# A change to a kernel

A Trainium2 kernel in raw Bass. Each change is traced through the code before it is run; then its result is given, and at the end why.

## The inputs

From the reference program:

~~~python
D_MODEL = 1024
BATCH = 1
SEQ = 256
DEPTH = 1
DEC_BATCH = 8
DEC_SEQ = 1
PAST_LEN = 2048
PAGE_SIZE = 128
N_BRANCH = 4
BR_WIDTH = D_MODEL // 2
N_GROUPS = 4
GROUP_CH = BR_WIDTH // N_GROUPS
CHUNK = 128
CONV_B_WIDTH = 3
POOL_WINDOWS = (2, 4, 8, 16)
POOL_STATE = max(POOL_WINDOWS) - 1
CONF_WIDTH = 31
N_EXPERTS = 64
TOP_K = 8
N_EXPERT_GROUPS = 8
TOPK_GROUPS = 4
D_EXPERT = D_MODEL // 4
D_SHARED = D_EXPERT
ROUTED_SCALE = 2.5
EPS = 1e-6
A_COLS = 2 * BR_WIDTH
B_COLS = 3 * BR_WIDTH
C_COLS = BR_WIDTH
D_COLS = 2 * BR_WIDTH
G_COLS = N_BRANCH * D_MODEL
IN_COLS = A_COLS + B_COLS + C_COLS + D_COLS + G_COLS
IN_SPLITS = (A_COLS, A_COLS + B_COLS, A_COLS + B_COLS + C_COLS, A_COLS + B_COLS + C_COLS + D_COLS)
kernel_name = "hybrid_gated_conv_pool_chunkmlp_moe_decoder_step"
~~~

The reference program's inputs, by name, type and shape:

~~~text
x_prompt: float32 [1, 256, 1024]
x_sample: float32 [8, 1, 1024]
state_conv: float32 [1, 8, 2, 512]
state_pool: float32 [1, 8, 15, 512]
state_conf: float32 [1, 8, 30, 512]
c_prompt: float32 [1, 1024]
c_sample: float32 [8, 1024]
ada_w: float32 [1, 1024, 6144]
ada_b: float32 [1, 6144]
norm1_g: float32 [1, 1024]
norm2_g: float32 [1, 1024]
w_in: float32 [1, 1024, 8192]
sgu_ln_g: float32 [1, 512]
sgu_ln_b: float32 [1, 512]
sgu_w: float32 [1, 4, 128, 128]
sgu_b: float32 [1, 4, 128]
conv_w: float32 [1, 3, 512]
pool_w: float32 [1, 4, 128, 128]
pool_scale: float32 [1, 512]
conf_w: float32 [1, 31, 512]
conf_b: float32 [1, 512]
conf_ln_g: float32 [1, 512]
conf_ln_b: float32 [1, 512]
w_branch: float32 [1, 4, 512, 1024]
w_out: float32 [1, 1024, 1024]
router_w: float32 [1, 1024, 64]
router_bias: float32 [1, 64]
e_gate: float32 [1, 64, 1024, 256]
e_up: float32 [1, 64, 1024, 256]
e_down: float32 [1, 64, 256, 1024]
s_gate: float32 [1, 1024, 256]
s_up: float32 [1, 1024, 256]
s_down: float32 [1, 256, 1024]
final_g: float32 [1024]
~~~

## The kernel

This version passes the check below. Parts that the changes do not touch are left out, as marked.

~~~python
from contextlib import ExitStack
import numpy as np
import concourse.bass as bass
from concourse import mybir
F32 = mybir.dt.float32
F32R = mybir.dt.float32r
I32 = mybir.dt.int32
BF16 = mybir.dt.bfloat16
ALU = mybir.AluOpType
ACT = mybir.ActivationFunctionType
AX = mybir.AxisListType
P = 128
D = 1024
KT = D // P
BR = D // 2
CT = BR // P
SEQ = 256
NS = 8
TOK = SEQ + NS
TILES = [(0, P), (P, P), (2 * P, NS)]
NC_ROWS = NS + 1
# ... lines 22 to 25 left out
FE = D // 4
EPS = 1e-6
ROUTED_SCALE = 2.5
BLK = 512
UNIT = BLK // 2
ADA_TILE = 32
ADA_COLS = BLK // 4
# ... lines 33 to 42 left out
FIRST_BRANCH = SPLIT_AT["win", 8 + 2 * BR_ORDER[0], 0]
PER_BRANCH = 6
# ... lines 45 to 50 left out
def jobs_of_mixer():
# ... lines 52 to 54 left out
    for kind, j in BLOCKS:
# ... lines 56 to 68 left out
        elif kind == "win":
# ... lines 70 to 77 left out
        elif kind == "br":
# ... lines 79 to 108 left out
ROUNDS = -(-TOK // CAP)
UNROLL = 4
NPARAM = 8
HALF = CAP // 2
# ... lines 113 to 118 stand in the diff
def bass_decoder_step(nc, x_prompt, x_sample, state_conv, state_pool, state_conf, c_prompt, c_sample,
                      ada_w, ada_b, norm1_g, norm2_g, w_in, sgu_ln_g, sgu_ln_b, sgu_w, sgu_b,
                      conv_w, pool_w, pool_scale, conf_w, conf_b, conf_ln_g, conf_ln_b,
                      w_branch, w_out, router_w, router_bias, e_gate, e_up, e_down,
# ... lines 123 to 125 left out
    with ExitStack() as ctx:
        def sb(name, shape, dt=F32):
            return ctx.enter_context(nc.sbuf_tensor(name, shape, dt))
        twins = {}
        def sb_twin(name, shape):
            t = sb(name, shape)
            at = nc.sbuf_base - 4 * int(np.prod(shape[1:]))
            twins[name] = nc.alloc_sbuf_tensor_at(name + "_r", shape, F32R, offset=at)
            return t
        def as_r(ap):
            return bass.AP(tensor=twins[ap.tensor.name], offset=ap.offset, ap=ap.ap)
        def sem(name):
            return ctx.enter_context(nc.semaphore(name))
        psum = ctx.enter_context(nc.psum_tensor("psum", [P, NBANK, 512], F32))
        wexp = sb_twin("wexp", [P, UNROLL, SLOTF])
# ... lines 141 to 144 left out
        def take(n):
            at = used[0]
            used[0] += n
            assert used[0] <= 2 * SLOTF
            return early[:, at:at + n]
# ... lines 150 to 158 left out
        convH = take(CT * NS * HC).rearrange("p (c s h) -> p c s h", c=CT, h=HC)
        poolH = take(CT * NS * HP).rearrange("p (c s h) -> p c s h", c=CT, h=HP)
        confH = take(CT * NS * HF).rearrange("p (c s h) -> p c s h", c=CT, h=HF)
# ... lines 162 to 168 stand in the diff
        AT_V = CT * TOK
        AT_LN, AT_SGU = AT_V + 3 * BR, AT_V + 5 * BR
        dcv = mid[:, 0:CT * TOK].rearrange("p (c t) -> p c t", c=CT)
        v_sb = mid[:, AT_V:AT_LN].rearrange("p (t c) -> p t c", t=3)
        lnv = mid[:, AT_LN:AT_SGU].rearrange("p (a c) -> p a c", a=2)
        sgub, poolw, wsT = [mid[:, AT_SGU + n * BR:AT_SGU + (n + 1) * BR].rearrange("p (g q) -> p g q", g=CT) for n in range(3)]
        crow = mid[0:NC_ROWS, 0:D]
# ... lines 176 to 181 stand in the diff
        rtb = sb("rtb", [P, NE])
        cT = sb("cT", [P, KT, NC_ROWS])
        prm = sb("prm", [P, CT, NPROW])
        S1 = sb("S1", [P, KT, NC_ROWS])
        G1 = sb("G1", [P, KT, NC_ROWS])
# ... lines 187 to 192 left out
        sel8 = sb("sel8", [NC_ROWS, P])
# ... lines 194 to 232 left out
        y_rows = mT[:, :, :].rearrange("p k t -> p (k t)")[:, 0:2 * D].rearrange("p (b d) -> p b d", b=2)
        xg = [xn[:, 0, :], xn[:, 1, :], xn[:, 2, :], bc[:, 2, :]]
        used[0] = 0
# ... lines 236 to 242 stand in the diff
        posm_job = in_mid(3 * NE).rearrange("p (t e) -> p t e", t=3)
        tab_job = in_mid(3 * NE * LISTC // 2).bitcast(BF16).rearrange("p (t e c) -> p t e c", t=3, c=LISTC)
        oh_job = in_mid(3 * P).bitcast(BF16).rearrange("p (b t c) -> p b t c", b=2, t=3)
# ... lines 246 to 256 left out
        squares = early[:, AT_CGP:AT_CGP + D]
# ... lines 258 to 264 left out
        sh_part = mTf[:, 1056:1056 + D].rearrange("p (h n) -> p h n", h=2)
# ... lines 266 to 271 left out
        names = """cnt_ready ld_c ya_ready v_stored sh_load ld_mod2 consts tables_zero x2_sq
                   sh_down_load h2_stored up_done down_done shared_done x_xt x_w even_load moe_done
                   fin_ready out_done pool_chain ld_stage wg_masked states_done w_hi w_lo h2_ready
                   lst_ready xt_done dma_may_go scatter_row_ready ys_act ys_dve x2_ready
                   ld_fin x_idx x_gat x_y x_sc even_taken fin_samples st_stored c_silu
                   x_norm h_split v_ready ws_ready ld_param pooled_ready g2_rows dconv_ready sq_ready
                   y_split m_split sel_ready oh_ready list_done shared_taken act_ready
# ... lines 279 to 285 stand in the diff
        scattered = [sem(f"scattered{b}") for b in range(2)]
        gu_full = [sem(f"gu_full{s}") for s in range(UNROLL)]
        down_full = [sem(f"down_full{s}") for s in range(UNROLL)]
        def col(c, r, n=P):
# ... lines 290 to 294 left out
        def free(ins, name):
            return ins.then_inc(bank_free[bank_of(name)[0]], 1)
# ... lines 297 to 299 left out
        def rows_of(i, t, n, a, b):
            return mod[0:n, i * D + a:i * D + b] if t == 2 else bc[0:n, i, a:b]
        def need(eng, sem_, value):
            if not isinstance(value, int) or value > 0:
                eng.wait_ge(sem_, value)
        def unit_source(kind, j, h):
# ... lines 306 to 308 left out
            at = j * BLK + h * UNIT
            return w[0, :, at:at + UNIT].rearrange("(k p) n -> p k n", p=P)
# ... lines 311 to 314 left out
        def low(u, q):
            view = unit_view(u)
            n = view.shape[2] // 2
            return view[:, :, q * n:(q + 1) * n]
# ... lines 319 to 327 left out
            eng.wait_ge(ring_full[i % RING], 16 * (i // RING + 1))
        w_gu = [wexp[:, s, 0:4096].rearrange("p (a k f) -> p k a f", a=2, k=KT) for s in range(UNROLL)]
        w_dn = [wexp[:, s, 4096:6144].rearrange("p (j n) -> p j n", j=2) for s in range(UNROLL)]
        def is_large(i, j):
# ... lines 332 to 337 stand in the diff
        fin_y = wexp[:, 1, :].rearrange("p (a t d) -> p a t d", a=2, t=3)
        def extra_passes(eng, step):
            eng.wait_ge(S["cnt_ready"], 1)
            longest = eng.value_load(cnt_i[0:1, 0:1], min_val=0, max_val=TOK)
# ... lines 342 to 347 left out
        def _(sp):
            sp.dma_start(crow[0:NS], c_sample).then_inc(S["ld_c"], 16)
            sp.dma_start(crow[NS:NC_ROWS], c_prompt).then_inc(S["ld_c"], 16)
# ... lines 351 to 355 left out
            def load_parameters():
                await_full(sp, ("modT", 3))
                load(mod[:, :], ada_b[0:1, 2 * D:].to_broadcast([NC_ROWS, 4 * D]), "ld_mod2")
# ... lines 359 to 371 left out
                load(bc[0:NC_ROWS, 2, :], norm2_g.to_broadcast([NC_ROWS, D]), "ld_param")
            for j in range(4):
                load_ada(j)
            for i, u in enumerate(SPLIT):
# ... lines 376 to 382 left out
                n, at = divmod(i - FIRST_BRANCH, PER_BRANCH)
                if i >= FIRST_BRANCH:
                    if (n, at) == (0, 3):
# ... lines 386 to 389 left out
                    if 0 < n < 4 and at == 2:
                        await_full(sp, ("ada", 3 + 2 * n))
                        load_ada(4 + 2 * n)
                    if n < 4 and at == 5:
# ... lines 394 to 406 left out
            def rows_of_expert(view, e):
                return view[e] if isinstance(e, int) else view[bass.ds(e, 1)].rearrange("e p n -> (e p) n")
            def expert_of(i, j):
                if isinstance(i, int) and i == 0:
                    return j
                at = UNROLL * i + j
                entry = order_i[0:1, at:at + 1] if isinstance(i, int) else order_i[0:1, bass.ds(at, 1)]
                return sp.value_load(entry, min_val=0, max_val=NE - 1)
            def load_gate_up(e, s):
                sp.dma_start(wexp[:, s, 0:2048], rows_of_expert(gate_v, e)).then_inc(gu_full[s], 16)
                sp.dma_start(wexp[:, s, 2048:4096], rows_of_expert(up_v, e)).then_inc(gu_full[s], 16)
# ... lines 418 to 428 left out
            def reload(i, s):
                n = UNROLL * i + s
                e = expert_of(i, s)
                sp.wait_ge(S["up_done"], n - 3)
                load_gate_up(e, s)
                pi, ps = (i if s else i - 1), (s - 1) % UNROLL
                if isinstance(pi, int) and pi == 0:
                    return
                before = expert_of(pi, ps)
                sp.wait_ge(S["down_done"], 2 * (n - 4))
                load_down(before, ps)
            sp.wait_ge(S["order_ready"], 1)
# ... lines 441 to 451 left out
            def extra(r, e, n):
                sp.wait_ge(S["x_xt"], n + 1)
                for at, view in ((0, gate_v), (2048, up_v), (4096, down_v)):
                    sp.dma_start(wexp[:, 0, at:at + 2048], view[bass.ds(e, 1)].rearrange("e p n -> (e p) n")).then_inc(S["x_w"], 16)
# ... lines 456 to 471 left out
        def _(pool):
            n_chain = [0]
            def link(ins):
                n_chain[0] += 1
                ins.then_inc(S["pool_chain"], 1)
# ... lines 477 to 527 left out
            def gather(i, j):
# ... lines 529 to 531 left out
                pool.sem_inc(S["dma_may_go"], 1)
# ... lines 533 to 536 left out
            def scatter(i, j):
# ... lines 538 to 542 left out
                pool.sem_inc(S["dma_may_go"], 1)
# ... lines 544 to 551 left out
            g.dma_start(fing, final_g.rearrange("(a d) -> a d", a=1).to_broadcast([P, D])).then_inc(S["ld_fin"], 16)
# ... lines 553 to 567 left out
            def extra(r, e, n):
                pool.wait_ge(S["x_idx"], n + 1)
                pool.sem_inc(S["dma_may_go"], 1)
# ... lines 571 to 574 left out
                pool.sem_inc(S["dma_may_go"], 1)
# ... lines 576 to 580 left out
            pool.sem_inc(S["moe_done"], 1)
# ... lines 582 to 590 left out
        def _(pe):
# ... lines 592 to 596 left out
            def full(ins, name):
                ins.then_inc(bank_full[bank_of(name)[0]], 1)
            def parts(kind, j, h, q=None):
# ... lines 600 to 603 left out
                return (as_r(high_room(u).rearrange("p (q k n) -> p k q n", q=2, k=KT)),
                        as_r(unit_view(u).rearrange("p k (q n) -> p k q n", q=2)))
            def mm3(out, a, b, start, stop):
                for x, y in ((0, 0), (0, 1), (1, 0)):
                    last = mm(out, a[x], b[y], start=start and x == y == 0, stop=stop and x == 1)
                return last
# ... lines 610 to 614 left out
            for k in range(KT):
                last = turn(out[:, k * NC_ROWS:(k + 1) * NC_ROWS], crow[:, k * P:(k + 1) * P], NC_ROWS)
            full(last, "cT")
            def ada(j):
# ... lines 619 to 622 left out
                for k in range(KT):
                    for q in range(4):
                        last = mm(out[q * ADA_TILE:q * ADA_TILE + NC_ROWS, 0:ADA_COLS], cT[:, k, :], w[:, k, q * ADA_COLS:(q + 1) * ADA_COLS],
                                  start=(k == 0), stop=(k == KT - 1), tile_position=(0, q * ADA_TILE))
                full(last, ("ada", j))
            def turn_mod(j):
                await_freed(pe, ("ada", j))
                out = claim(("modT", j))
                for c in range(CT):
                    last = turn(out[:, c * NC_ROWS:(c + 1) * NC_ROWS], mod[:, (CT * j + c) * P:(CT * j + c + 1) * P], NC_ROWS)
# ... lines 633 to 638 left out
            pe.wait_ge(S["ld_prow"], 7 * 16)
# ... lines 640 to 652 left out
            def spread(i):
                for h in range(2):
                    out = claim(("bc", i, h))
                    at = i * D + h * BLK
                    full(mm(out, sel8[:, :], mod[:, at:at + BLK], start=True, stop=True), ("bc", i, h))
            def columns(j, names):
                for c, name in enumerate(names):
                    w = parts("win", j, c // 2, c % 2)
                    out = claim(name)
                    for k in range(KT):
                        if (j, c) == (1, 0):
                            pe.wait_ge(S["h_split"], k + 1)
                        last = mm3(out[:, 0:TOK], [x[:, k, :] for x in w], [as_r(hT_hi[:, k, :]), as_r(hT[:, k, :])],
                                   start=(k == 0), stop=(k == KT - 1))
                    full(last, name)
            def state(name, made_of, src, at, n):
                await_freed(pe, made_of)
                out = claim(name)
                for c in range(CT):
                    last = turn(out[0:n, c * P:(c + 1) * P], src[:, c, at:at + n], P)
# ... lines 673 to 712 left out
            for n, k in enumerate(BR_ORDER):
# ... lines 714 to 729 left out
                for d in range(KT):
# ... lines 731 to 734 left out
                    at = d % 2 * P
                    for c in range(CT):
                        last = mm3(out[:, 0:TOK], [x[:, c, at:at + P] for x in w], [as_r(y_hi[:, c, :]), as_r(ybr[:, k, c, :])],
# ... lines 738 to 744 left out
            def turn_h(t):
                t0, n = TILES[t]
                pe.wait_ge(S["h2_ready"], MIX_ORDER.index(t) + 1)
                for h in range(2):
                    out = claim(("h2T", t, h))
                    for k in range(4 * h, 4 * h + 4):
                        last = turn(out[:, (k % 4) * n:(k % 4 + 1) * n], xn[0:n, t, k:D:KT], n)
                    full(last, ("h2T", t, h))
            for t, j in MIX_JOBS:
                t0, n = TILES[t]
                out = claim(("mix", t, j))
                for h in range(2):
                    w = parts("out", j, h)
                    for k in range(KT):
                        if (t, j, h) == (2, 0, 0):
                            pe.wait_ge(S["m_split"], k + 1)
                        last = mm3(out[0:n, h * UNIT:(h + 1) * UNIT].rearrange("p (q n) -> p q n", q=2), [as_r(m_hi[:, k, t0:t0 + n]), as_r(mT[:, k, t0:t0 + n])],
# ... lines 762 to 777 left out
            def shared_product(name, a, j):
                out = claim((name, j))
                for k in range(KT):
                    last = mm(out[:, 0:TOK], sh_gu[:, k, a, j:FE:2], hT[:, k, :], start=(k == 0), stop=(k == KT - 1))
# ... lines 782 to 794 left out
            def token_list(i, j):
# ... lines 796 to 799 left out
                sorted_ = not (isinstance(i, int) and i == 0)
                hot, c = (oh_job, LISTC) if sorted_ else (oh, 2)
                for t in range(3):
                    rhs = (tab_job if sorted_ else tab)[:, t, :, :].rearrange("p e c -> p (e c)")
                    rhs = rhs[:, c * e:c * e + c] if isinstance(e, int) else rhs[:, bass.ds(c * e, c)]
# ... lines 805 to 826 left out
            def turn_rows(i, j):
                e = UNROLL * i + j
                pe.wait_ge(gathered[j], 16 * (i + 1))
                need(pe, S["xgt_act"], e)
                need(pe, S["xgt_dve"], e)
                for k in range(KT):
                    n = P if k == 0 else rows_used(i, j)
                    last = turn(psum[:, 5 + k // 4, (k % 4) * P:(k % 4) * P + n], xg[j][0:n, k:D:KT], n)
                last.then_inc(S["xt_done"], 1)
            def up(i, j, ks):
                e = UNROLL * i + j
                x, w = xgT[j % 2], w_gu[j]
                if ks[0] == 0:
                    pe.wait_ge(S["xgt_act"], e + 1)
                    pe.wait_ge(S["xgt_dve"], e + 1)
# ... lines 842 to 848 stand in the diff
                        last = mm(psum[0:HALF, j % 2, 0:FE], x[:, k, 0:HALF], w[:, k, 1], start=(k == 0), stop=(k == KT - 1), tile_position=(0, 0))
                if ks[-1] == KT - 1:
                    last.then_inc(S["up_done"], 1)
            def turn_act(i, j):
                e = UNROLL * i + j
                pe.wait_ge(S["act_ready"], e + 1)
                need(pe, S["actT_ready"], e)
                for h in range(2):
                    n = P if h == 0 else rows_used(i, j)
                    last = turn(psum[:, 2, h * P:h * P + n], act[0:n, j % 2, h:FE:2], n)
                last.then_inc(S["tact_done"], 1)
            def down(i, j):
                e = UNROLL * i + j
                a, w = actT[:, j % 2], w_dn[j]
                pe.wait_ge(S["actT_ready"], e + 1)
                pe.wait_ge(down_full[j], 16 * (i + 1))
                if isinstance(e, int) and e == 0:
                    pe.wait_ge(S["shared_taken"], 6)
                need(pe, S["ys_act"], e)
                if is_large(i, j):
# ... lines 869 to 882 left out
            def turn_for_sort():
                pe.wait_ge(S["sort_in"], 1)
                for t in range(3):
                    last = turn(psum[:, 2, t * P:(t + 1) * P], slot_gate[:, t].rearrange("p a e -> p (a e)"), P)
                last.then_inc(S["sort_turned"], 1)
            def sort():
                pe.wait_ge(S["sort_back"], 1)
                pe.wait_ge(S["sort_rank"], 1)
                for t in range(3):
                    mm(psum[:, 2, t * P:(t + 1) * P], slot_gate_T[:, t, :], to_job[:].rearrange("p a e -> p (a e)"), start=True, stop=True)
                mm(psum[:, 2, 3 * P:3 * P + NE], expert[:, :], to_job[:, 0, :], start=True, stop=True).then_inc(S["sort_out"], 1)
            def body(i, first=False, last=False):
                for j in range(UNROLL):
# ... lines 896 to 898 left out
                    if prev:
                        if first and j == 1:
                            pe.wait_ge(S["job_ready"], 1)
# ... lines 902 to 923 left out
            def extra(r, e, n):
# ... lines 925 to 930 left out
                for k in range(KT):
                    last = turn(psum[:, 5 + k // 4, (k % 4) * P:(k % 4 + 1) * P], xg[0][:, k:D:KT], P)
# ... lines 933 to 935 left out
                for k in range(KT):
                    last = mm(psum[:, 0, :], xgT[0][:, k, :], w_gu[0][:, k], start=(k == 0), stop=(k == KT - 1))
                last.then_inc(S["x_gu"], 1)
                pe.wait_ge(S["x_act"], n + 1)
                for h in range(2):
                    last = turn(psum[:, 2, h * P:(h + 1) * P], act[:, 0, h:FE:2], P)
# ... lines 942 to 949 left out
        def _(ac):
            n_chain = [0]
            def link(ins):
                n_chain[0] += 1
                ins.then_inc(S["act_chain"], 1)
# ... lines 955 to 957 left out
            F = nc.scalar.activation
            load(x_sb[:, 0:2, :], x_prompt[0].rearrange("(t p) d -> p t d", p=P), "ld_x")
            load(x_sb[0:NS, 2, :], x_sample[:, 0, :], "ld_x")
            load(mod[:, 0:2 * D], ada_b[0:1, 0:2 * D].to_broadcast([NC_ROWS, 2 * D]), "ld_mod")
            ac.wait_ge(S["ld_c"], 32)
            F(crow[:, :], crow[:, :], ACT.Silu).then_inc(S["c_silu"], 1)
            load(prow[R_CONFW:R_CONFW + 31], conf_w[0], "ld_prow")
            load(prow[R_CONVW:R_CONVW + 3], conv_w[0], "ld_prow")
            for r, p in ((R_CONFB, conf_b), (R_CLNG, conf_ln_g), (R_CLNB, conf_ln_b), (R_PSC, pool_scale)):
                load(prow[r:r + 1], p, "ld_prow")
            load(prow[R_N1G:R_N1G + 2], norm1_g.rearrange("a (r c) -> (a r) c", r=2), "ld_prow")
            def row_norm(src_sem, value, done):
                ac.wait_ge(src_sem, value)
                for t, (t0, n) in enumerate(TILES):
                    last = F(xn[0:n, t, :], x_sb[0:n, t, :], ACT.Square, accum_out=st[0:n, t, 0:1])
                link(last)
                F(st[:, :, 1], st[:, :, 0], ACT.Sqrt, scale=1.0 / D, bias=epsc[:, 0:1]).then_inc(done, 1)
# ... lines 975 to 977 left out
            def split_until(end):
                for m in range(n_split[0], min(end, 2 * len(SPLIT))):
# ... lines 980 to 984 left out
                    elif u == ("out", 0, 1):
                        await_full(ac, ("pr", 1, KT - 1))
                    elif m < AHEAD:
# ... lines 988 to 991 left out
                    F(as_r(high(u, q)), low(u, q), ACT.Copy).then_inc(S["w_hi"], 1)
# ... lines 993 to 995 left out
            def h_high(k):
                ac.wait_ge(S["h_prompt"], k + 1)
                ac.wait_ge(S["h_ready"], k + 1)
                F(as_r(hT_hi[:, k, :]), hT[:, k, :], ACT.Copy).then_inc(S["h_hi"], 1)
            for half in range(2):
                ac.wait_ge(S["g1_ready"], half + 1)
                for k in range(4 * half, 4 * half + 4):
                    b = await_full(ac, ("hT", k))
                    F(hT[:, k, 0:SEQ], b[:, 0:SEQ], ACT.Identity, scale=G1[:, k, NS:NC_ROWS], bias=S1[:, k, NS:NC_ROWS]).then_inc(S["h_prompt"], 1)
# ... lines 1005 to 1010 left out
            def z_out(j, func, dst, reader):
                for c in range(CT):
# ... lines 1013 to 1016 left out
                    free(F(dst(c), b[:, 0:TOK], func), ("z", j, c))
            def state_rows(name, rows, h, prompt, sample):
                b = await_full(ac, name)
                free(F(rows[0:h + NS, :], b[0:h + NS, :], ACT.Copy), name)
# ... lines 1021 to 1025 left out
            for c in range(CT):
                while_pe_on("win", 6, c // 2, c % 2)
                if c == 1:
                    ac.wait_ge(S["v_mean"], 1)
                    F(st[:, :, 6], st[:, :, 5], ACT.Sqrt, bias=epsc[:, 0:1]).then_inc(S["v_std"], 1)
            state_rows("st_conf", st_conf, HF, conf_p, conf_s)
            z_out(3, ACT.Copy, lambda c: tmpT[:, c, :], 6)
# ... lines 1033 to 1037 left out
            z_out(5, ACT.Copy, lambda c: zcP[:, c, HP:], None)
# ... lines 1039 to 1042 left out
            def spread_out(i):
                for h in range(2):
# ... lines 1045 to 1047 left out
                    free(F(bc[:, i, h * BLK:(h + 1) * BLK], b[:, :], ACT.Copy), ("bc", i, h))
            def split_y(n, k):
# ... lines 1050 to 1055 left out
                elif k != 2:
                    ac.wait_ge(S["ya_ready" if k == 0 else "yd_ready"], CT)
                F(as_r(y_hi), ybr[:, k], ACT.Copy).then_inc(S["y_hi_ready"], 1)
            def merged_high(q):
                ac.wait_ge(S["mrg_ready"], q + 1)
                F(as_r(m_hi[:, 2 * q:2 * q + 2, :]), mT[:, 2 * q:2 * q + 2, :], ACT.Copy).then_inc(S["m_hi_ready"], 1)
            for n, k in enumerate(BR_ORDER):
                if n < 3:
                    split_y(n, k)
                else:
                    await_freed(ac, "cmean")
                    F(tmpT[:, :, :], dcv[:, :, :], ACT.Square).then_inc(S["sq_ready"], 1)
                if n:
                    spread_out(n - 1)
                for d in range(KT):
# ... lines 1071 to 1074 left out
                    free(F(sg[:, d, :], b[:, 0:TOK], ACT.Sigmoid), ("zg", k, d))
                    if n == 3 and d == 3:
                        b = await_full(ac, "cvar")
                        free(F(stat[:, 0, :], b[:, 0:TOK], ACT.Sqrt, bias=epsc[:, 0:1]), "cvar")
                    if n == 3 and d == 5:
                        ac.wait_ge(S["dn_ready"], 1)
                        for c in range(CT):
                            F(ybr[:, 3, c, :], dcv[:, c, :], ACT.Silu, scale=col(c, R_CLNG), bias=col(c, R_CLNB)).then_inc(S["yd_ready"], 1)
# ... lines 1083 to 1089 left out
            def h2_out(t):
                t0, n = TILES[t]
                for h in range(2):
                    b = await_full(ac, ("h2T", t, h))
                    free(F(hT[:, 4 * h:4 * h + 4, t0:t0 + n], b[:, 0:4 * n].rearrange("p (k c) -> p k c", k=4), ACT.Copy), ("h2T", t, h))
            for m, t in enumerate(MIX_ORDER):
                t0, n = TILES[t]
                ac.wait_ge(S["x2_ready"], X2_AT[t])
                link(F(squares[0:n, :], x_sb[0:n, t, :], ACT.Square, accum_out=st[0:n, t, 0:1]))
                F(st[0:n, t, 1:2], st[0:n, t, 0:1], ACT.Sqrt, scale=1.0 / D, bias=epsc[0:n, 0:1]).then_inc(S["x2_sq"], 1)
# ... lines 1100 to 1103 left out
            for t, (t0, n) in enumerate(TILES):
                last = F(sc[0:n, t, :], b[0:n, t * NE:(t + 1) * NE], ACT.Sigmoid)
            free(last, "logit")
            spread_out(3)
            for j in range(2):
                b = await_full(ac, ("shared_gate", j))
                free(F(sh_silu[:, j, :], b[:, 0:TOK], ACT.Silu), ("shared_gate", j))
            def rows_out(i, j):
                e = UNROLL * i + j
# ... lines 1113 to 1118 stand in the diff
                n = rows_used(i, j)
                ac.wait_ge(S["tact_done"], e + 1)
                need(ac, S["down_done"], 2 * e - 2)
                F(actT[:, j % 2, :, 0:n], psum[:, 2, 0:2 * P].rearrange("p (h c) -> p h c", h=2)[:, :, 0:n], ACT.Copy).then_inc(S["actT_ready"], 1)
            def gate_out(i, j):
                e = UNROLL * i + j
                n = rows_used(i, j)
                ac.wait_ge(S["up_done"], e + 1)
                need(ac, S["act_ready"], e - 1)
                F(silu[0:n, j % 2, :], psum[CAP - n:CAP, j % 2, 0:FE] if n < CAP else psum[:, j % 2, 0:FE], ACT.Silu).then_inc(S["silu_ready"], 1)
            def y_out(i, j):
                e = UNROLL * i + j
                n = rows_used(i, j)
# ... lines 1132 to 1148 stand in the diff
            body(1)
            body(2)
            with ac.Fori(3, NE // UNROLL - 1) as i:
# ... lines 1152 to 1155 left out
            def extra(r, e, n):
                ac.wait_ge(S["x_gu"], n + 1)
                F(silu[:, 0, :], psum[:, 0, 0:FE], ACT.Silu).then_inc(S["x_silu"], 1)
                ac.wait_ge(S["x_tact"], n + 1)
                F(actT[:, 0], psum[:, 2, 0:2 * P].rearrange("p (h c) -> p h c", h=2), ACT.Copy).then_inc(S["x_actT"], 1)
            F(sqrt_first[:], epsc[:], ACT.Sqrt)
            extra_passes(ac, extra)
            for t, (t0, n) in enumerate(TILES):
                if t == 2:
                    ac.wait_ge(S["fin_samples"], 1)
                else:
                    ac.wait_ge(S["fin_red"], t + 1)
                link(F(xn[0:n, t, :], x_sb[0:n, t, :], ACT.Square, accum_out=st[0:n, t, 0:1]))
                F(st[0:n, t, 1:2], st[0:n, t, 0:1], ACT.Sqrt, scale=1.0 / D, bias=epsc[0:n, 0:1]).then_inc(S["fin_sq"], 1)
        @block.vector
        def _(ve):
            n_chain = [0]
            V = nc.vector
            def mark(ins):
                n_chain[0] += 1
                ins.then_inc(S["dve_chain"], 1)
                return n_chain[0]
            def link(ins):
                ve.wait_ge(S["dve_chain"], mark(ins))
# ... lines 1180 to 1195 left out
            free(V.tensor_copy(cT[:].rearrange("p k r -> p (k r)"), b[:, 0:KT * NC_ROWS]), "cT")
            n_low = [0]
            def lows_until(end):
                for m in range(n_low[0], min(end, 2 * len(SPLIT))):
                    u, q = SPLIT[m // 2], m % 2
                    ve.wait_ge(S["w_hi"], m + 1)
                    V.tensor_tensor(as_r(low(u, q)), low(u, q), as_r(high(u, q)).bitcast(F32), ALU.subtract).then_inc(S["w_lo"], 1)
# ... lines 1203 to 1205 left out
            def ada_out(j):
                b = await_full(ve, ("ada", j))
                for q in range(4):
                    at = (j if j < 4 else j - 4) * BLK + q * ADA_COLS
                    last = V.tensor_tensor(mod[:, at:at + ADA_COLS], b[q * ADA_TILE:q * ADA_TILE + NC_ROWS, 0:ADA_COLS], mod[:, at:at + ADA_COLS], ALU.add)
                free(last, ("ada", j))
            def shift_out(j):
                b = await_full(ve, ("modT", j))
                free(V.tensor_copy(S1[:, CT * j:CT * (j + 1), :].rearrange("p k r -> p (k r)"), b[:, 0:CT * NC_ROWS]), ("modT", j))
            def gain_out(j):
                b = await_full(ve, ("modT", j))
                gain = prm[:, :, R_N1G + j - 2:R_N1G + j - 1].to_broadcast([P, CT, NC_ROWS])
                ins = V.scalar_tensor_tensor(G1[:, CT * (j - 2):CT * (j - 1), :], b[:, 0:CT * NC_ROWS].rearrange("p (c r) -> p c r", c=CT), 1.0, gain,
                                             ALU.add, ALU.mult)
                free(ins, ("modT", j))
                await_freed(ve, ("modT", j))
                ve.sem_inc(S["g1_ready"], 1)
            def h_low(k):
                ve.wait_ge(S["h_hi"], k + 1)
                V.tensor_tensor(as_r(hT[:, k, :]), hT[:, k, :], as_r(hT_hi[:, k, :]).bitcast(F32), ALU.subtract).then_inc(S["h_split"], 1)
# ... lines 1226 to 1231 left out
            ve.wait_ge(S["ld_mod"], 16)
# ... lines 1233 to 1263 left out
            def v_scaled(t):
                n = TILES[t][1]
                free(V.tensor_scalar(v_sb[0:n, t, :], psum[0:n, bank_of(("vt", t))[0], :], st[0:n, t, 4:5], st[0:n, t, 7:8], ALU.subtract, ALU.mult), ("vt", t))
# ... lines 1267 to 1276 left out
            def short_taps(h):
                for c in range(CT):
# ... lines 1279 to 1283 left out
                    else:
                        ve.wait_ge(S["dve_chain"], short[c])
                        V.scalar_tensor_tensor(ybr[:, 1, c, 0:SEQ], cgP[:, c, h:h + SEQ], w, ybr[:, 1, c, 0:SEQ], ALU.mult, ALU.add)
                        short[c] = mark(V.scalar_tensor_tensor(ybr[:, 1, c, SEQ:], past, w, ybr[:, 1, c, SEQ:], ALU.mult, ALU.add))
            def pooled(c):
# ... lines 1289 to 1297 left out
                V.scalar_tensor_tensor(ybr[:, 2, c, win - 1:SEQ], src[:, HP + win - 1:HP + SEQ], 1.0 / win, own[:, win - 1:], ALU.mult, ALU.subtract)
                link(V.tensor_tensor(src[:, HP:HP + win - 1], src[:, HP:HP + win - 1], rc[:, 0:win - 1], ALU.mult))
                V.tensor_tensor(ybr[:, 2, c, 0:win - 1], src[:, HP:HP + win - 1], own[:, 0:win - 1], ALU.subtract)
# ... lines 1301 to 1307 left out
                V.scalar_tensor_tensor(ybr[:, 2, c, SEQ:], part, 1.0 / win, new, ALU.mult, ALU.subtract).then_inc(S["pooled_ready"], 1)
            taps = [0] * CT
            def conf_taps(h):
                for c in range(CT):
# ... lines 1312 to 1314 left out
                    else:
                        ve.wait_ge(S["dve_chain"], taps[c])
# ... lines 1317 to 1366 left out
            for c in range(CT):
                b = await_full(ve, ("z", 2, c))
                ve.wait_ge(S["dve_chain"], short[c])
# ... lines 1370 to 1388 left out
            def merged_low(q):
                d = 2 * q
                ve.wait_ge(S["m_hi_ready"], q + 1)
                V.tensor_tensor(as_r(mT[:, d:d + 2, :]), mT[:, d:d + 2, :], as_r(m_hi[:, d:d + 2, :]).bitcast(F32), ALU.subtract).then_inc(S["m_split"], 2)
# ... lines 1393 to 1397 left out
            for n, k in enumerate(BR_ORDER):
                if n == 3:
                    b = await_full(ve, "cmean")
                    free(V.tensor_tensor(dcv[:, :, :], dcv[:, :, :], b[:, 0:TOK].unsqueeze(1).to_broadcast([P, CT, TOK]), ALU.subtract), "cmean")
# ... lines 1402 to 1417 left out
                if n == 2:
                    ve.wait_ge(S["dve_chain"], n_chain[0])
                    ve.sem_inc(S["dconv_ready"], 1)
                ve.wait_ge(S["y_hi_ready"], n + 1)
                V.tensor_tensor(as_r(ybr[:, k]), ybr[:, k], as_r(y_hi).bitcast(F32), ALU.subtract).then_inc(S["y_split"], 1)
                for d in range(KT):
# ... lines 1424 to 1427 left out
                    if d == 3:
                        ada_out(5 + 2 * n)
                        if n == 2:
                            await_freed(ve, ("ada", 9))
                            V.scalar_tensor_tensor(mod[:, 2 * D:3 * D], mod[:, 2 * D:3 * D], 1.0, bc[0:NC_ROWS, 2, :], ALU.add, ALU.mult).then_inc(S["g2_rows"], 1)
                    if d % 2 == 0:
                        continue
                    if n:
                        await_freed(ve, ("pr", k, d))
                        ins = V.tensor_tensor(mT[:, d - 1:d + 1, :], mT[:, d - 1:d + 1, :], sg[:, d - 1:d + 1, :], ALU.add)
                        ins.then_inc(S["mrg_ready"] if n == 3 else S["sg_used"], 1)
# ... lines 1439 to 1443 left out
                if 0 < n < 3:
                    ve.wait_ge(S["sg_used"], n * KT // 2)
            assert next_tap[0] == HF + 1
# ... lines 1447 to 1450 left out
            for t, j in MIX_JOBS:
# ... lines 1452 to 1461 left out
                mark(V.tensor_tensor(xn[0:n, t, :], x_sb[0:n, t, :], rows_of(2, t, n, 0, D), ALU.mult))
                ve.wait_ge(S["x2_sq"], m + 1)
                link(V.reciprocal(st[0:n, t, 2:3], st[0:n, t, 1:2]))
                V.scalar_tensor_tensor(xn[0:n, t, :], xn[0:n, t, :], st[0:n, t, 2:3], rows_of(1, t, n, 0, D), ALU.mult, ALU.add).then_inc(S["h2_ready"], 1)
# ... lines 1466 to 1509 left out
            def one_hot(i, j):
                e = UNROLL * i + j
                n = rows_used(i, j)
                at, hot = (posm, oh) if isinstance(i, int) and i == 0 else (posm_job, oh_job)
                need(ve, S["list_done"], e - 1)
                for t in range(3):
                    p = at[:, t, e:e + 1] if isinstance(e, int) else at[:, t, bass.ds(e, 1)]
                    last = V.tensor_scalar(hot[:, j % 2, t, 0:n], iota_f[:, 0:n], p, None, ALU.is_equal)
                last.then_inc(S["oh_ready"], 1)
            def list_out(i, j):
# ... lines 1520 to 1525 left out
                if isinstance(i, int) and i == 0:
# ... lines 1527 to 1535 left out
                n = rows_used(i, j)
                V.tensor_copy(scatter_row[0:n, j, :], idx[0:n, j, :]).then_inc(S["scatter_row_ready"], 1)
            def rows_out(i, j):
                e = UNROLL * i + j
# ... lines 1540 to 1545 stand in the diff
                ve.wait_ge(S["silu_ready"], e + 1)
                need(ve, S["tact_done"], e - 1)
                n = rows_used(i, j)
                b = psum[:, j % 2, FE:2 * FE] if n == CAP else psum[0:n, j % 2, 0:FE]
# ... lines 1550 to 1557 left out
            def sort_in():
# ... lines 1559 to 1563 left out
                V.tensor_copy(slot_gate[:, :, 1, :], tab[:, :, :, 1]).then_inc(S["sort_in"], 1)
# ... lines 1565 to 1571 left out
                last.then_inc(S["sort_rank"], 1)
                ve.wait_ge(S["sort_turned"], 1)
                V.tensor_copy(slot_gate_T.rearrange("p t c -> p (t c)"), psum[:, 2, 0:3 * P]).then_inc(S["sort_back"], 1)
            def sort_out():
                ve.wait_ge(S["sort_out"], 1)
                V.tensor_copy(order_i[:], psum[0:1, 2, 3 * P:3 * P + NE]).then_inc(S["order_ready"], 1)
                b = psum[:, 2, 0:3 * P].rearrange("p (t a e) -> p t a e", t=3, a=2)
                V.tensor_copy(posm_job, b[:, :, 0, :])
                link(V.tensor_copy(tab_job[:, :, :, 2], b[:, :, 1, :]))
                link(V.tensor_tensor(rest, b[:, :, 1, :], tab_job[:, :, :, 2], ALU.subtract))
                link(V.tensor_copy(tab_job[:, :, :, 3], rest))
# ... lines 1583 to 1598 stand in the diff
                        y_out(pi, pj)
                    else:
                        sort_out()
                        one_hot(i + 1, j)
# ... lines 1603 to 1605 left out
            def take_shared():
                await_freed(ve, ("bc", 3, 1))
                for t, (t0, n) in enumerate(TILES):
                    for h in range(2):
# ... lines 1610 to 1614 left out
                        if h:
                            ve.wait_ge(S["dve_chain"], n_chain[0])
# ... lines 1617 to 1638 left out
            def extra(r, e, n):
                for t in range(3):
                    last = V.tensor_scalar(oh[:, 0, t, :], iota_f[:], posm[:, t, bass.ds(e, 1)], float(-CAP * r), ALU.subtract, ALU.is_equal)
# ... lines 1642 to 1646 left out
                V.tensor_copy(xgT[0], psum[:, 5:7, :].rearrange("p b (k c) -> p (b k) c", k=4)).then_inc(S["x_xgt"], 1)
                ve.wait_ge(S["x_silu"], n + 1)
                V.scalar_tensor_tensor(act[:, 0, :], psum[:, 0, FE:2 * FE], gcol[:, 0, :], silu[:, 0, :], ALU.mult, ALU.mult).then_inc(S["x_act"], 1)
# ... lines 1650 to 1653 left out
            for t, (t0, n) in enumerate(TILES):
                link(V.tensor_tensor(fin_y[0:n, 0, t], fin_y[0:n, 0, t], rows_of(3, t, n, 0, D), ALU.mult))
                V.tensor_tensor(x_sb[0:n, t, :], x_sb[0:n, t, :], fin_y[0:n, 0, t], ALU.add).then_inc(S["even_taken"], 1)
            extra_passes(ve, extra)
            for t in range(2):
                n = TILES[t][1]
                ve.wait_ge(fin_ld[t], 16)
                link(V.tensor_tensor(fin_y[0:n, 1, t], fin_y[0:n, 1, t], rows_of(3, t, n, 0, D), ALU.mult))
                ve.wait_ge(S["even_taken"], t + 1)
                V.tensor_tensor(x_sb[0:n, t, :], x_sb[0:n, t, :], fin_y[0:n, 1, t], ALU.add).then_inc(S["fin_red"], 1)
            ve.wait_ge(S["ld_fin"], 16)
            for t, (t0, n) in enumerate(TILES):
                ve.wait_ge(S["fin_sq"], t + 1)
# ... lines 1667 to 1673 left out
_OUTS = [(1, SEQ, D), (NS, 1, D), (1, 1, HC, BR), (1, 1, HP, BR), (1, 1, HF, BR),
         (1, NS, HC, BR), (1, NS, HP, BR), (1, NS, HF, BR), (1, NS, 1, BR)]
def kernel(**inputs):
# ... lines 1677 to 1686 left out
    args.append(nc.dram_tensor("h_table", (TOK, D), F32, kind="Internal").ap())
    args.append(nc.dram_tensor("y_even", (TOK, D), F32, kind="Internal").ap())
    args.append(nc.dram_tensor("y_odd", (TOK, D), F32, kind="Internal").ap())
# ... lines 1690 to 1692 left out
~~~

## The check

Each version is built for the chip and then run in the instruction-level simulator with its race detector on. The run must end, and the outputs must be finite and agree with the reference within bounds. A version can fail by a data race, a semaphore race, a deadlock, NaN or inf, wrong values, a read of memory that it has not written, or a refusal by the build. The simulator fills memory that was never written with NaN and refuses most reads of bytes that still belong to an earlier tile.

## Change 1, to the kernel above

~~~diff
--- before.py
+++ after.py
@@ -113,6 +113,8 @@
 FIXED = 4
 LARGE = 2 * UNROLL + (NE - 2 * UNROLL) // 2
 RANK_SCALE = float(1 << 20)
+FIRST_SPLIT = 2
+PIECES = 4
 SLOTF = 2 * KT * FE + 2 * D
 LISTC = 6
 TOK_HI = 256
@@ -162,7 +164,8 @@
         x_sb = sb("x_sb", [P, 3, D])
         xn = sb_twin("xn", [P, 3, D])
         hT = sb_twin("hT", [P, KT, TOK])
-        mod = sb("mod", [NC_ROWS, 4 * D])
+        mod_room = sb_twin("mod_room", [P, 4 * D])
+        mod = mod_room[0:NC_ROWS, :]
         bc = sb("bc", [P, 4, D])
         mT = sb_twin("mT", [P, KT, TOK])
         mid = sb_twin("mid", [P, 5 * D + 64])
@@ -176,6 +179,8 @@
         ada_room = [rooms[:, a * KT * BLK:(a + 1) * KT * BLK] for a in range(3)] + [early[:, 0:KT * BLK], mid[:, AT_V:AT_V + KT * BLK]]
         sh_gu = mid[:, CT * TOK:CT * TOK + 2 * KT * FE].rearrange("p (a k f) -> p k a f", a=2, k=KT)
         xgT = [mid[:, at:at + D].rearrange("p (k c) -> p k c", k=KT) for at in (0, 4 * D)]
+        xg_high = mid[:, 3 * D:4 * D].rearrange("p (k c) -> p k c", k=KT)
+        gu_high = mod_room[:, :].rearrange("p (k a f) -> p k a f", k=KT, a=2)
         w00 = sb("w00", [NS, CT])
         wdiag = sb("wdiag", [NS, CT, NS])
         rtw = sb("rtw", [P, KT, NE])
@@ -236,7 +241,7 @@
         def in_mid(n):
             at = CT * TOK + used[0]
             used[0] += n
-            assert at + n <= 4 * D
+            assert at + n <= 3 * D
             return mid[:, at:at + n]
         slot_gate = in_mid(6 * NE).rearrange("p (t a e) -> p t a e", t=3, a=2)
         slot_gate_T = in_mid(3 * P).rearrange("p (t c) -> p t c", t=3)
@@ -279,7 +284,7 @@
                     tact_done x_oh x_list x_xgt x_gu x_act x_tact x_actT
                    x_dn act_chain ld_x x_sq g1_ready h_prompt h_ready h_hi v_mean
                    v_std y_hi_ready dn_ready yd_ready mrg_ready m_hi_ready
-                   silu_ready x_silu fin_red fin_sq dve_chain ld_mod sg_used  xgt_act xgt_dve actT_ready sort_in sort_rank sort_turned sort_back sort_out job_ready order_ready ld_prow""".split()
+                   silu_ready x_silu fin_red fin_sq dve_chain ld_mod sg_used  xgt_act xgt_dve actT_ready sort_in sort_rank sort_turned sort_back sort_out job_ready order_ready ld_prow xg_hi gu_hi gu_lo""".split()
         S = {n: sem(n) for n in names}
         fin_ld = [sem(f"fin_ld{t}") for t in range(3)]
         gathered = [sem(f"gathered{b}") for b in range(UNROLL)]
@@ -332,6 +337,12 @@
             return isinstance(i, int) and i < 2 or j % 2 == 0
         def rows_used(i, j):
             return CAP if is_large(i, j) else HALF
+        def is_split(i, j):
+            return not (isinstance(i, int) and i < FIRST_SPLIT) and j % 2 == 0
+        def pieces_until(i, j, p):
+            return PIECES * (2 * (i - FIRST_SPLIT) + j // 2) + p + 1
+        def gu_piece(view, p):
+            return view[:, 2 * p:2 * p + 2]
         gate_v = e_gate[0].rearrange("e (p k) f -> e p (k f)", k=KT)
         up_v = e_up[0].rearrange("e (p k) f -> e p (k f)", k=KT)
         down_v = e_down[0].rearrange("e (p j) n -> e p (j n)", j=2)
@@ -842,7 +853,12 @@
                     pe.wait_ge(gu_full[j], 32 * (i + 1))
                     need(pe, S["act_ready"], e - 1)
                 for k in ks:
-                    if is_large(i, j):
+                    if is_split(i, j):
+                        if k % 2 == 0:
+                            pe.wait_ge(S["gu_lo"], pieces_until(i, j, k // 2))
+                        last = mm3(psum[:, j % 2, :].rearrange("p (a f) -> p a f", a=2), [as_r(xg_high[:, k, :]), as_r(x[:, k, :])],
+                                   [as_r(gu_high[:, k]), as_r(w[:, k])], start=(k == 0), stop=(k == KT - 1))
+                    elif is_large(i, j):
                         last = mm(psum[:, j % 2, :].rearrange("p (a f) -> p a f", a=2), x[:, k, :], w[:, k], start=(k == 0), stop=(k == KT - 1))
                     else:
                         mm(psum[HALF:CAP, j % 2, 0:FE], x[:, k, 0:HALF], w[:, k, 0], start=(k == 0), stop=(k == KT - 1), tile_position=(0, HALF))
@@ -1113,6 +1129,13 @@
                 n = rows_used(i, j)
                 ac.wait_ge(S["xt_done"], e + 1)
                 need(ac, S["up_done"], e - 1)
+                if is_split(i, j):
+                    for h in range(2):
+                        ins = F(as_r(xg_high[:, 4 * h:4 * h + 4, :]), psum[:, 5 + h, :].rearrange("p (k c) -> p k c", k=4), ACT.Copy)
+                        ins.then_inc(S["xg_hi"], 1)
+                    ac.wait_ge(S["xg_hi"], 2 * (2 * (i - FIRST_SPLIT) + j // 2) + 2)
+                    ac.sem_inc(S["xgt_act"], 1)
+                    return
                 F(xgT[j % 2][:, 0:4, 0:n], psum[:, 5, :].rearrange("p (k c) -> p k c", k=4)[:, :, 0:n], ACT.Copy).then_inc(S["xgt_act"], 1)
             def act_out(i, j):
                 e = UNROLL * i + j
@@ -1132,17 +1155,34 @@
                 ac.wait_ge(S["down_done"], 2 * e + 1)
                 need(ac, scattered[j % 2], 16 * (2 * i + j // 2))
                 F(y_rows[0:n, j % 2, 0:BLK], psum[CAP - n:CAP, 3, :], ACT.Copy).then_inc(S["ys_act"], 1)
+            def gu_highs(i, j, ps):
+                if not is_split(i, j):
+                    return
+                e = UNROLL * i + j
+                if ps[0] == 0:
+                    ac.wait_ge(gu_full[j], 32 * (i + 1))
+                    ac.wait_ge(S["up_done"], e - 1)
+                for p in ps:
+                    F(as_r(gu_piece(gu_high, p)), gu_piece(w_gu[j], p), ACT.Copy).then_inc(S["gu_hi"], 1)
             def body(i, first=False, last=False):
                 for j in range(UNROLL):
                     prev = not (first and j == 0)
                     pi, pj = (i if j else i - 1), (j - 1) % UNROLL
+                    ahead = (i if j < 2 else i + 1), 2 - j // 2 * 2
+                    more = not (last and j >= 2)
                     if prev:
                         act_out(pi, pj)
+                    if more and j % 2:
+                        gu_highs(*ahead, (2,))
                     gate_out(i, j)
+                    if more and j % 2:
+                        gu_highs(*ahead, (3,))
                     if not (last and j == UNROLL - 1):
                         rows_out(i if j < 3 else i + 1, (j + 1) % UNROLL)
                     if prev:
                         y_out(pi, pj)
+                    if more and j % 2 == 0:
+                        gu_highs(*ahead, (0, 1))
             await_full(ac, ("shared_up", 1))
             rows_out(0, 0)
             body(0, first=True)
@@ -1540,6 +1580,13 @@
                 n = rows_used(i, j)
                 ve.wait_ge(S["xt_done"], e + 1)
                 need(ve, S["up_done"], e - 1)
+                if is_split(i, j):
+                    for h in range(2):
+                        ve.wait_ge(S["xg_hi"], 2 * (2 * (i - FIRST_SPLIT) + j // 2) + h + 1)
+                        ins = V.tensor_tensor(as_r(xgT[0][:, 4 * h:4 * h + 4, :]), psum[:, 5 + h, :].rearrange("p (k c) -> p k c", k=4),
+                                              as_r(xg_high[:, 4 * h:4 * h + 4, :]).bitcast(F32), ALU.subtract)
+                    ins.then_inc(S["xgt_dve"], 1)
+                    return
                 V.tensor_copy(xgT[j % 2][:, 4:8, 0:n], psum[:, 6, :].rearrange("p (k c) -> p k c", k=4)[:, :, 0:n]).then_inc(S["xgt_dve"], 1)
             def gated(i, j):
                 e = UNROLL * i + j
@@ -1583,16 +1630,31 @@
                 link(V.tensor_tensor(rest, rest, tab_job[:, :, :, 3], ALU.subtract))
                 V.tensor_copy(tab_job[:, :, :, 4], rest).then_inc(S["job_ready"], 1)
                 ve.wait_ge(S["job_ready"], 1)
+            def gu_lows(i, j, ps):
+                if not is_split(i, j):
+                    return
+                for p in ps:
+                    ve.wait_ge(S["gu_hi"], pieces_until(i, j, p))
+                    V.tensor_tensor(as_r(gu_piece(w_gu[j], p)), gu_piece(w_gu[j], p), as_r(gu_piece(gu_high, p)).bitcast(F32),
+                                    ALU.subtract).then_inc(S["gu_lo"], 1)
             def body(i, first=False, last=False):
                 for j in range(UNROLL):
                     prev = not (first and j == 0)
                     pi, pj = (i if j else i - 1), (j - 1) % UNROLL
+                    ahead = (i if j < 2 else i + 1), 2 - j // 2 * 2
+                    more = not (last and j >= 2)
+                    if more and j % 2:
+                        gu_lows(*ahead, (0, 1))
                     if not prev:
                         sort_in()
                     elif not last:
                         one_hot(i + 1, j)
                     keep_scatter_row(i, j)
+                    if more and j % 2:
+                        gu_lows(*ahead, (2,))
                     gated(i, j)
+                    if more and j % 2:
+                        gu_lows(*ahead, (3,))
                     if not (last and j == UNROLL - 1):
                         rows_out(i if j < 3 else i + 1, (j + 1) % UNROLL)
                     if prev:
~~~

### Trace

1. Hunks in order.
- `FIRST_SPLIT = 2`, `PIECES = 4`: constants.
- `mod` becomes rows 0..8 of a twinned tensor `mod_room` [128, 4096].
- `xg_high` is `mid[:, 3072:4096]`; `gu_high` is all of `mod_room`.
- The `in_mid` limit drops from 4D to 3D.
- Semaphores `xg_hi`, `gu_hi`, `gu_lo` are added.
- Helpers `is_split`, `pieces_until`, `gu_piece` are added.
- PE `up`: split jobs use `mm3` on bank 0 and wait on `gu_lo`.
- ScalarE `rows_out`: reads banks 5 and 6 into `xg_high`, then raises `xgt_act` with `sem_inc`.
- ScalarE `gu_highs`: copies `w_gu[j]` to `gu_high` in four pieces, called from `body`.
- VectorE `rows_out`: writes low halves into `xgT[0]`.
- VectorE `gu_lows`: subtracts in place in `w_gu[j]`, called from `body`.

2. Space. `mod` was [9, 4096] fp32, which is 16384 bytes per partition. The allocator takes those bytes on every partition, so [128, 4096] costs the same, and the twin is placed over it. No growth.

3. `in_mid`: start `CT * TOK` = 1056, new limit 3072, so 2016 words. The printed takes are slot_gate 384, slot_gate_T 384, posm_job 192, tab_job 3·64·6/2 = 576, oh_job 384, total 1920. That leaves 96. `rest`, `expert` and `to_job` are defined in lines left out; if `rest` (192 words if it is three by 64) came from `in_mid`, the assert would fire. The deciding lines are left out, so this stays a residual risk.

4. Does a live tensor sit under `xg_high`? `sh_gu` covers mid 1056..5151. It belongs to the shared expert. `xgT[1]`, at 4096, is written under it by `rows_out(0, 1)` already, in job 1; `xg_high` first appears in job 8, later. The printed `in_mid` tensors end at 1056+1920 = 2976, below 3072. `xgT[0]` is 0..1023. No overlap.

5. `gu_high` over `mod`. The first write is job (2,0), at the end of ScalarE's `body(1)` with j=2. The last printed reader of `mod` is PE `spread(3)`; ScalarE's `spread_out(3)` has waited for those full banks before any body. VectorE's writes and the loads of `mod` precede that matmul. Partitions 9..127 were never written, but `F(as_r(gu_piece(gu_high, p)), ...)` covers all 128 partitions before either reader.

6. Which jobs? `is_split` holds for i ≥ 2, j even. In `body(1)`, j=0,1 give ahead (1,2), not split; j=2,3 give (2,0), split. In the loop i=3..14, j=2 gives (i+1,0), a non-int, hence split. In the last body, i=15, j=0,1 give (15,2), and j=2,3 are cut by `more`. In `body(0)`, (0,2) and (1,0) are not split. Split jobs number 28, and `gu_hi` ends at 112. `pieces_until` for (2,0) gives 1..4, for (2,2) 5..8, for (15,2) 109..112: this matches the issue order 0,1,2,3 on both engines.

7. `gu_high` reuse: job e' was preceded by split job e'-2. `ac.wait_ge(S["up_done"], e - 1)` means jobs through e'-2 have finished `up`. PE raises that count on its last matmul, and matmuls complete in program order. At (2,0) it asks for 7, already seen by `gate_out(1, 2)`. Closed.

8. Weight slot: `ac.wait_ge(gu_full[j], 32 * (i + 1))` asks for both complete DMAs, the full count, so every byte has landed. Reload n waits for `up_done` ≥ n-3, so slot j is reloaded only after job n-4's matmuls, which themselves waited on `gu_lo`. Hence no DMA increment for the following round can meet this wait. VectorE subtracts piece p only after `gu_hi` for p. ScalarE meanwhile reads other pieces, whose k rows are disjoint addresses.

9. PSUM banks 5 and 6. ScalarE reads bank 5, then 6. VectorE waits for h+1 increments of `xg_hi` before touching bank 5+h. So VectorE on 5 can meet ScalarE only on 6. The Trainium skill's PSUM page makes two engines in one bank and quadrant a collision, reads included; here the banks differ. All 128 columns per k are written, since `rows_used` is `CAP` for even j.

10. Next writer of banks 5/6: `turn_rows` needs `xgt_act` and `xgt_dve` ≥ e. A bare `sem_inc` by the sequencer does not wait for the datapath. Does it fire early? `ac.wait_ge(S["xg_hi"], 2 * (2 * (i - FIRST_SPLIT) + j // 2) + 2)` stands before it, and those counts come from the activations themselves: 2 for (2,0), 4 for (2,2). The preceding `xgt_act` increment is also seen by PE before it raises the `xt_done` on which this call waits. No two increments compete.

11. `xg_high` and `xgT[0]` reuse: both `rows_out` functions wait for `up_done` ≥ e-1, covering job e-2, the previous even job. `up` waits for both `xgt` counts at e+1, so high and low are complete.

12. Deadlock, odd iteration e, ahead job e+1. ScalarE issues pieces 0,1 at the end of iteration e-1; its waits are gate loads that need `up_done` ≥ e-2, and `up_done` ≥ e, which `gate_out(e-1)` already met. VectorE's `gu_lows` for 0,1 then pass. Piece 2 follows `act_out(e-1)`, which needs `gated(e-1)` from VectorE's previous iteration. Piece 3 follows `gate_out(e)`, which needs `up(e)`; VectorE needs piece 3 only after `gated(e)`, itself dependent on that same `gate_out`. `up(e+1)` waits first for `rows_out(e+1)`, which follows all four pieces on both engines. PE's `body` order is partly left out; on printed waits there is no cycle.

13. Operands. `w[:, k]` is [128, 2, 256] and `gu_high[:, k]` the same; the output is bank 0 as (a f), the 512-column limit exactly. `gu_piece` has three free dimensions, within the three-pattern form of `tensor_tensor`. VectorE takes one PSUM input at most, and all starts are partition 0. All four matmul operands are written through `as_r`, and `wexp`, `mid`, `mod_room` have twins.

14. Values: hi·hi + hi·lo + lo·hi, `start` at k=0 on the first product only, `stop` on the last. PE waits at k=0,2,4,6 for pieces 0..3, each holding rows 2p and 2p+1. Odd jobs and `extra` use freshly loaded plain weights and plain `xgT`.

15. Weighing: no printed line gives a race, cycle or wrong value. The riskiest access is the in-place subtraction of `w_gu[j]`, closed by the `gu_hi` wait and by PE's `gu_lo` wait. The remaining doubt is the 96-word margin of step 3, on unseen lines, which would be a build refusal. The forecast is a pass.

Verdict before the run: it passes the check (chance of passing: 80 in 100).

### Result

The version read memory that it had not written, or went out of bounds.

~~~text
RuntimeError: Attempt to read data for sbuf tensor mod_room (id: 13) accessed memory that's potentially conflicting with
  - mod_room_r_52 (line 135, 
~~~

## Trying a fix

The message, cut after "(line 135,", reports a read through `mod_room` of bytes last written through its twin `mod_room_r`, tensor `mod_room_r_52`. `gu_high = mod_room[:, :]` hands all 4096 words to the split weights, and `gu_highs` writes them through `as_r`. Step 5 took `spread(3)` for the last reader of `mod`, but `rows_of(3, 2, n, 0, D)` returns `mod[0:8, 3072:4096]`, and VectorE multiplies `fin_y` by it after the job loop. Piece 3 has destroyed those gates. A repair can keep eight rows across the split jobs and put them back before any final reader. Partitions 32 to 39 of `x_sb[:, 2, :]` are likely idle and need no new space; restoring into `mod` also serves any left-out reader.

~~~diff
--- before.py
+++ after.py
@@ -1656,4 +1656,6 @@
                     if more and j % 2:
                         gu_lows(*ahead, (3,))
+                    if last and j == UNROLL - 1:
+                        link(V.tensor_copy(mod[0:NS, 3 * D:4 * D], x_sb[32:32 + NS, 2, :]))
                     if not (last and j == UNROLL - 1):
                         rows_out(i if j < 3 else i + 1, (j + 1) % UNROLL)
@@ -1668,4 +1670,5 @@
             def take_shared():
                 await_freed(ve, ("bc", 3, 1))
+                link(V.tensor_copy(x_sb[32:32 + NS, 2, :], mod[0:NS, 3 * D:4 * D]))
                 for t, (t0, n) in enumerate(TILES):
                     for h in range(2):
~~~

The save precedes the six `shared_taken` counts that `down(0)` awaits, hence the first `gu_highs`. The restore follows `gated(15, 3)`, so `up_done` 64 covers every split matmul; `link` completes it before the last `ys_dve`, and therefore before the final loads. It writes through `mod_room`, so later reads match. The risks are a left-out use of those `x_sb` partitions, and a second fault that the first one hid. A pass is likelier than not. Chance of passing: 77 in 100.

The patched version passed the check.

The run confirms that the sample gates survive the split jobs; it was not run on a chip. The patch cures the fault and keeps all four pieces. It adds two VectorE copies, and `link` makes the engine wait for each. That partitions 32 to 39 of `x_sb` were idle, that the `shared_taken` counts follow the save, and that the last `ys_dve` orders the final loads, rested on left-out lines. Neither copy was tested alone.

## Why change 1 failed

A buffer may serve as scratch only where no later reader, through any view, needs the old contents, or where those are saved and put back before that reader, as the patch does. `rows_of` returns `mod[0:n, i * D + a:i * D + b] if t == 2`, so the gate rows of the samples live until the final sums. Before the change no printed line wrote `mod` once the mixer had finished with it, and that protected them.

From the code, a chip would be harmed too: the sample rows would be scaled by high halves of expert weights (not run).

The trace in hindsight. Step 5 went wrong: "The last printed reader of `mod` is PE `spread(3)`". It did not follow the readers that reach `mod` through `rows_of`, which is printed; the final loop over `TILES` reaches t = 2 after all experts.

Step 15, "no printed line gives a race, cycle or wrong value", is false for the same reason: it put the risk on `w_gu[j]`, which the waits do close, and missed the one that mattered. The doubt kept from step 3 was unfounded: the run reached a simulated read, so the `in_mid` assert had held. The counts of 28 split jobs and 112 pieces recount correctly, and the patched version keeps them.

To carry over. When a change reuses a buffer as scratch, list its later readers, both direct ones and those through every helper that returns a view of it, in each branch of the helper, and compare their rows and columns with the scratch range.
